# A change to a kernel

A Trainium2 kernel in raw Bass. Each change is traced through the code before it is run; then its result is given, and at the end why.

## The inputs

From the reference program:

~~~python
D_MODEL = 1024
BATCH = 1
SEQ = 128
DEPTH = 2
DEC_BATCH = 1
DEC_SEQ = 128
PAST_LEN = 128
GRID_W = 64
D_CONV = 512
N_HEADS = 8
HEAD_DIM = 64
V_DIM = 2 * HEAD_DIM
ATTN_W = N_HEADS * V_DIM
AXIS_DIM = HEAD_DIM // 2
ROPE_BASE = 10000.0
Q_BLOCK = 128
D_FF = 2816
N_EXPERTS = 8
TOP_K = 2
D_FF_EXPERT = 1408
N_DENSE = (DEPTH + 1) // 2
N_MOE = DEPTH // 2
ALPHA = (2 * DEPTH) ** 0.25
BETA = (8 * DEPTH) ** -0.25
LN_EPS = 1e-5
D_IN = 3 * D_CONV + 3 * ATTN_W + 2 * D_MODEL
IN_SPLITS = [D_CONV, 2 * D_CONV, 3 * D_CONV, 3 * D_CONV + ATTN_W, 3 * D_CONV + 2 * ATTN_W,
             3 * D_CONV + 3 * ATTN_W, 3 * D_CONV + 3 * ATTN_W + D_MODEL]
kernel_name = 'hybrid_diffusion_conv_diffattn_step'
_drawn_inputs = setup_inputs
def setup_inputs(seed: int = 0) -> dict:
    key = jax.random.key(seed)
    ks = iter(jax.random.split(key, 40))
    def nrm(shape, scale):
        return jax.random.normal(next(ks), shape, jnp.float32) * scale
    d = D_MODEL
    return {
        'x_prompt': nrm((BATCH, SEQ, d), 1.0),
        'x_sample': nrm((DEC_BATCH, DEC_SEQ, d), 1.0),
        'cache_k': nrm((DEC_BATCH, DEPTH, N_HEADS, PAST_LEN, V_DIM), 1.0),
        'cache_v': nrm((DEC_BATCH, DEPTH, N_HEADS, PAST_LEN, V_DIM), 1.0),
        'c': nrm((DEC_BATCH, d), 1.0),
        'c_ctx': nrm((d,), 1.0),
        'ln_in_g': 1.0 + nrm((d,), 0.02),
        'ln_in_b': nrm((d,), 0.02),
        'ada_w': nrm((DEPTH, d, 6 * d), 0.5 * d ** -0.5),
        'ada_b': nrm((DEPTH, 6 * d), 0.02),
        'w_in': nrm((DEPTH, d, D_IN), d ** -0.5),
        'conv_w': nrm((DEPTH, 3, D_CONV), 0.5),
        'conv_b': nrm((DEPTH, D_CONV), 0.02),
        'w_conv_out': nrm((DEPTH, D_CONV, d), D_CONV ** -0.5),
        'lam_q1': nrm((DEPTH, HEAD_DIM), 0.1),
        'lam_k1': nrm((DEPTH, HEAD_DIM), 0.1),
        'lam_q2': nrm((DEPTH, HEAD_DIM), 0.1),
        'lam_k2': nrm((DEPTH, HEAD_DIM), 0.1),
        'subln_g': 1.0 + nrm((DEPTH, V_DIM), 0.02),
        'w_attn_out': nrm((DEPTH, ATTN_W, d), ATTN_W ** -0.5),
        'w_out': nrm((DEPTH, d, d), BETA * d ** -0.5),
        'ln1_g': 1.0 + nrm((DEPTH, d), 0.02),
        'ln1_b': nrm((DEPTH, d), 0.02),
        'ln2_g': 1.0 + nrm((DEPTH, d), 0.02),
        'ln2_b': nrm((DEPTH, d), 0.02),
        'ffn_w_gate': nrm((N_DENSE, d, D_FF), d ** -0.5),
        'ffn_w_up': nrm((N_DENSE, d, D_FF), d ** -0.5),
        'ffn_w_down': nrm((N_DENSE, D_FF, d), BETA * D_FF ** -0.5),
        'moe_router': nrm((N_MOE, d, N_EXPERTS), d ** -0.5),
        'moe_w_gate': nrm((N_MOE, N_EXPERTS, d, D_FF_EXPERT), d ** -0.5),
        'moe_w_up': nrm((N_MOE, N_EXPERTS, d, D_FF_EXPERT), d ** -0.5),
        'moe_w_down': nrm((N_MOE, N_EXPERTS, D_FF_EXPERT, d), BETA * D_FF_EXPERT ** -0.5),
    }
def setup_inputs(seed=0):
    import zlib
    import numpy as np
    out = dict(_drawn_inputs(seed))
    spreads = {}
    factors = {'ln_in_b': 2.677,
     'conv_b': 31.312,
     'lam_q1': 7.013,
     'lam_k1': 8.0,
     'lam_q2': 6.765,
     'lam_k2': 8.0,
     'subln_g': 39.687,
     'ln_in_g': 2.774}
    for name, (base, spread) in spreads.items():
        noise = np.random.default_rng([zlib.crc32(name.encode()), seed]).standard_normal(out[name].shape)
        drawn = base * np.exp(spread * noise) if base else spread * noise
        out[name] = __import__('jax').numpy.asarray(drawn.astype(out[name].dtype))
    for name, factor in factors.items():
        out[name] = (out[name] * factor).astype(out[name].dtype)
    return out
~~~

## The kernel

This version passes the check below. Parts that the changes do not touch are left out, as marked.

~~~python
import math
from contextlib import ExitStack
import concourse.bass as bass
from concourse import mybir
F32 = mybir.dt.float32
F32R = mybir.dt.float32r
ALU = mybir.AluOpType
ACT = mybir.ActivationFunctionType
AX_X = mybir.AxisListType.X
P = 128
D = 1024
KD = D // P
T = 128
G = 2
DEPTH = 2
# ... lines 16 to 24 left out
COL = 512
D_IN = 6656
IN_BLOCKS = D_IN // COL
ADA_BLOCKS = 6 * D // COL
# ... lines 29 to 43 left out
B_GB, B_GC, B_U, B_Q, B_K, B_V, B_GCONV, B_GATTN = 0, 1, 2, 3, 5, 7, 9, 11
# ... lines 45 to 47 left out
def program(nc, a, out):
    with ExitStack() as ctx:
        def sb(name, shape, dt=F32):
            return ctx.enter_context(nc.sbuf_tensor(name, shape, dt))
        def sem(name):
            return ctx.enter_context(nc.semaphore(name))
# ... lines 54 to 56 left out
        xT_hi = sb("xT_hi", [P, KD, G, T], F32R)
        xT_lo = sb("xT_lo", [P, KD, G, T], F32R)
# ... lines 59 to 61 left out
        x = sb("x", [P, G, D])
# ... lines 63 to 65 left out
        ident = sb("ident", [P, P])
        ada_rows = sb("ada_rows", [P, 2, COL])
        pick = sb("pick", [P, G * QUAD])
        cond = sb("cond", [P, G, KD])
        cond_st = sb("cond_st", [P, KD, 32 + G * (QUAD - 1)])
        adaT = sb("adaT", [P, DEPTH, 6, KD, G])
        modA = sb("modA", [P, 2 * DEPTH, KD, G])
        modB = sb("modB", [P, 2 * DEPTH, KD, G])
# ... lines 74 to 90 left out
        r_raw = sb("r_raw", [P, KD, NE])
        r_hi = sb("r_hi", [P, KD, 66], F32R)
        r_lo = sb("r_lo", [P, KD, 66], F32R)
# ... lines 94 to 97 left out
        before = sb("before", [P, P])
# ... lines 99 to 108 left out
        bank = [ctx.enter_context(nc.psum_tensor(f"bank{i}", [P, COL], F32)) for i in range(8)]
        x_rows = nc.dram_tensor("x_rows", [(PASSES + 1) * P, D], F32, kind="Internal").ap()
        gate_rows = nc.dram_tensor("gate_rows", [2 * DEPTH, G, D], F32, kind="Internal").ap()
        y_rows = nc.dram_tensor("y_rows", [PASSES * P, D], F32, kind="Internal").ap()
        flat = work[:, :, :].rearrange("p b n -> p (b n)")
        xhat = flat[:, B_V * 1024:(B_V + 2) * 1024].rearrange("p (g d) -> p g d", g=G)
        modulated = flat[:, B_Q * 1024:(B_Q + 2) * 1024].rearrange("p (g k t) -> p g k t", g=G, k=KD)
        gate_bc = [[flat[:, b * 1024:(b + 1) * 1024] for b in bs] for bs in ((B_K, B_K + 1), (B_U, B_GATTN + 1))]
# ... lines 117 to 149 left out
        raw_in = [[sem(f"raw_in{i}_{u}") for u in range(2)] for i in range(SLOTS)]
        hi_done = sem("hi_done")
        lo_done = sem("lo_done")
        parts_free = sem("parts_free")
        in_out0 = sem("in_out0")
        in_out1 = sem("in_out1")
        ld_vec, ld_x, ld_small, ld_lam = sem("ld_vec"), sem("ld_x"), sem("ld_small"), sem("ld_lam")
        ld_c, ld_cache, ld_ln = sem("ld_c"), sem("ld_cache"), sem("ld_ln")
        stored, kv_kept = sem("stored"), sem("kv_kept")
        ident_ok, const_ok = sem("ident_ok"), sem("const_ok")
        pool_s, dve_s, act_s = sem("pool_s"), sem("dve_s"), sem("act_s")
        c_zero, c_t, silu_ok, cond_zero, ada_sum, ada_out = (
            sem(n) for n in ("c_zero", "c_t", "silu_ok", "cond_zero", "ada_sum", "ada_out"))
        vec_t, vec_ok = sem("vec_t"), sem("vec_ok")
        stats_ok, std_ok, nmr_ok, xhat_ok, x_ok = (sem(n) for n in ("stats_ok", "std_ok", "nmr_ok", "xhat_ok", "x_ok"))
        group_out = sem("group_out")
        ada_cols, ada_kept, coef_ok = sem("ada_cols"), sem("ada_kept"), sem("coef_ok")
        xhat_t, mod_act, mod_dve, mod_hi, mod_ok = (sem(n) for n in ("xhat_t", "mod_act", "mod_dve", "mod_hi", "mod_ok"))
        gcu_ok, conv_t, conv_f, conv_hi, conv_ok = (
            sem(n) for n in ("gcu_ok", "conv_t", "conv_f", "conv_hi", "conv_ok"))
        conv_out = sem("conv_out")
        lam_dot, lam_exp, roped = sem("lam_dot"), sem("lam_exp"), sem("roped")
        j_qk, j_qkT, j_s, j_max, j_exp, j_p, j_pT, j_pTc, j_o, j_oc, j_sq = (
            sem(n) for n in ("j_qk", "j_qkT", "j_s", "j_max", "j_exp", "j_p", "j_pT", "j_pTc", "j_o", "j_oc", "j_sq"))
# ... lines 174 to 180 stand in the diff
        y_ok, y_sent, y_kept, y_gated = (sem(n) for n in ("y_ok", "y_sent", "y_kept", "y_gated"))
        y_in = [[sem(f"y_in{i}_{g}") for g in range(G)] for i in range(2)]
        r_zero, r_parts, r_mm, r_row, r_col, r_max, r_exp = (
            sem(n) for n in ("r_zero", "r_parts", "r_mm", "r_row", "r_col", "r_max", "r_exp"))
        Q_LAYER = (IN_BLOCKS + 5) // SLOTS
        Q_EXPERT = PER_EXPERT // SLOTS
        turn0 = [0, Q_LAYER + DENSE_PARTS * Q_EXPERT]
        N_FIXED = (turn0[1] + Q_LAYER) * SLOTS
        TICKS = PARTS * IN_BLOCKS
        STEP0 = 2 * PARTS + 2
        LATE_GATE = 9
        GCU_AT = PARTS * LATE_GATE
        CONV_AT = [GCU_AT + 1 + 3 * c for c in range(KC)]
        def job_at(tick, behind):
            j = (tick - behind - STEP0) // 2
            return j if (tick - behind - STEP0) % 2 == 0 and 0 <= j < JOBS else None
        def conv_at(tick):
            return CONV_AT.index(tick) if tick in CONV_AT else None
        def quads(l):
            return (1, 2, 3) if l == 0 else (4, 5)
# ... lines 201 to 319 left out
        def _(pool):
# ... lines 321 to 327 left out
            then(pool.memset(ident[:, :], 0.0))
            then(pool.affine_select(out=ident[:, :], in_=ident[:, :], compare_op=ALU.not_equal, fill=1.0, base=0,
# ... lines 330 to 341 left out
            pool.dma_start(bias_rows[0:DEPTH * 6 * KD, :], a["ada_b"].rearrange("l (n p) -> (l n) p", p=P)).then_inc(ld_vec, 16)
# ... lines 343 to 348 left out
            for n, (g, b) in enumerate(((a["ln_in_g"], a["ln_in_b"]), (a["ln1_g"][0], a["ln1_b"][0]),
                                        (a["ln2_g"][0], a["ln2_b"][0]), (a["ln1_g"][1], a["ln1_b"][1]))):
                vec(V_LN + n * 16, g, KD)
                vec(V_LN + n * 16 + KD, b, KD)
# ... lines 353 to 371 left out
            def load_ln(n):
                g, b = [(a["ln_in_g"], a["ln_in_b"]), (a["ln1_g"][0], a["ln1_b"][0]), (a["ln2_g"][0], a["ln2_b"][0]),
                        (a["ln1_g"][1], a["ln1_b"][1]), (a["ln2_g"][1], a["ln2_b"][1])][n]
                pool.dma_start(ln_gb[n][:, 0, :], g.unsqueeze(0).to_broadcast([P, D])).then_inc(ld_ln, 16)
                pool.dma_start(ln_gb[n][:, 1, :], b.unsqueeze(0).to_broadcast([P, D])).then_inc(ld_ln, 16)
            def make_x(n):
                pool.wait_ge(ld_ln, 32 * (n + 1))
                for g in range(G):
                    pool.wait_ge(xhat_ok, G * n + g + 1)
                    then(pool.tensor_tensor(x[:, g, :], xhat[:, g, :], ln_gb[n][:, 0, :], ALU.mult))
                    then(pool.tensor_tensor(x[:, g, :], x[:, g, :], ln_gb[n][:, 1, :], ALU.add))
                pool.sem_inc(x_ok, 1)
            for l in range(DEPTH):
                if l:
                    pool.wait_ge(j_sq, JOBS * l)
                for i, name in enumerate(("lam_q1", "lam_k1", "lam_q2", "lam_k2")):
                    pool.dma_start(lamv[:, i, :], a[name][l].unsqueeze(0).to_broadcast([P, HD])).then_inc(ld_lam, 16)
                pool.wait_ge(in_out0, IN_BLOCKS * l + 1)
                if l == 0:
                    load_ln(0)
                pool.dma_start(cache[:, 0], a["cache_k"][0, l].rearrange("h t d -> t h d")).then_inc(ld_cache, 16)
                pool.dma_start(cache[:, 1], a["cache_v"][0, l].rearrange("h t d -> t h d")).then_inc(ld_cache, 16)
                make_x(2 * l)
                pool.wait_ge(in_out0, IN_BLOCKS * l + 6)
                for i, (b0, o) in enumerate(((B_K, out[2]), (B_V, out[3]))):
                    for half in range(2):
                        pool.dma_start(o[0, l, 4 * half:4 * half + 4].rearrange("h t d -> t h d"),
# ... lines 399 to 413 stand in the diff
                    make_x(1)
                    load_ln(2)
                    then(pool.memset(x_slot, 0.0))
                    for i in range(PASSES + 1):
                        pool.dma_start(x_rows[i * P:(i + 1) * P, :], x_slot).then_inc(rows_zero, 16)
                    for p in range(NE, PASSES):
                        pool.dma_start(y_rows[p * P:(p + 1) * P, :], x_slot).then_inc(rows_zero, 16)
                    pool.wait_ge(rows_zero, 16 * (PASSES + 1 + PASSES - NE))
                    rests(turn0[1], 0)
            pool.wait_ge(rows_ok, 1)
            for g in range(G):
                pool.wait_ge(xt_ok, 2 * g + 2)
                for i in range(2):
                    pool.indirect_dma_start(x_rows, bass.IndirectOffsetOnAxis(ap=row_no[:, i, g:g + 1], axis=0),
                                            tokens[:, g, :], None).then_inc(x_sent, 16)
            make_x(3)
            load_ln(4)
            pool.wait_ge(y_kept, 16)
            for g in range(G):
                for i in range(2):
                    pool.indirect_dma_start(best_y[i][:, g, :], None, y_rows,
# ... lines 435 to 439 left out
            pool.wait_ge(kv_kept, 64 * DEPTH)
        @block.scalar
        def _(act):
# ... lines 443 to 447 left out
            def hi(q, s, units=range(PARTS), kind=FULL):
                for unit in units:
# ... lines 450 to 455 left out
                    nc.scalar.activation(w_hi[:, unit, 0:n], raw[:, r, at:at + n], ACT.Copy).then_inc(hi_done, 1)
# ... lines 457 to 459 left out
            def ln_scale(n, g):
                act.wait_ge(nmr_ok, G * n + g + 1)
                if n % 2 == 1:
                    act.wait_ge(kv_kept, 64 * (n // 2 + 1))
                nc.scalar.activation(xhat[:, g, :], x[:, g, :], ACT.Identity, bias=nmr[:, g:g + 1], scale=rstd[:, g:g + 1])\
                    .then_inc(xhat_ok, 1)
            def modulate(n, g):
                act.wait_ge(xhat_t, G * n + g + 1)
                for k in range(4):
                    ins = nc.scalar.activation(modulated[:, g, k, :], bank[4 * g][:, k * T:(k + 1) * T], ACT.Identity,
                                               bias=modB[:, n, k, g:g + 1], scale=modA[:, n, k, g:g + 1])
                ins.then_inc(mod_act, 1)
                act.wait_ge(mod_act, G * n + g + 1)
                act.wait_ge(mod_dve, G * n + g + 1)
                nc.scalar.activation(xT_hi[:, :, g, :], modulated[:, g, :, :], ACT.Copy).then_inc(mod_hi, 1)
            def to_next(n, q):
                hi(q, 0, (0, 1))
                ln_std(n, 0)
                ln_scale(n, 0)
                hi(q, 0, (2,))
                act.wait_ge(coef_ok, n + 1)
                modulate(n, 0)
                hi(q, 0, (3,))
                ln_std(n, 1)
                ln_scale(n, 1)
                modulate(n, 1)
            def ada_copy(i):
                act.wait_ge(ada_sum, 2 * QUAD * (i + 1))
# ... lines 488 to 496 stand in the diff
                    ahead = j < PER_EXPERT - 1 or not last
                    if ahead:
                        hi(nq, ns, (0, 1), n)
                    if j in (2, 4, 6):
                        c = j // 2 - 1
                        k0, k1 = DOWN[c]
                        act.wait_ge(hT_t, ec * CHUNKS + (c + 1))
                        for g in range(G):
                            ins = nc.scalar.activation(hT_hi[:, k0:k1, g, :],
                                                       bank[2 + g][:, 0:(k1 - k0) * T].rearrange("p (k t) -> p k t", t=T),
                                                       ACT.Copy)
                        ins.then_inc(hT_hi_ok, 1)
                    if ahead:
                        hi(nq, ns, (2, 3), n)
                    if j in (0, 2, 4):
                        n = WIDE[j // 2]
                        multiplied(act, q + j // SLOTS, j % SLOTS)
                        for g in range(G):
                            ins = nc.scalar.activation(h[:, g, j // 2 * COL:j // 2 * COL + n], bank[g][:, 0:n], ACT.Silu)
                        ins.then_inc(g_silu, 1)
            def gathered(p):
                for i in range(2):
                    act.wait_ge(gx_t, p + 1)
                    nc.scalar.activation(xT_hi[:, 4 * i:4 * i + 4, 0, :], four(bank[i]), ACT.Copy).then_inc(gx_hi, 1)
            def one_pass(q, p, last):
                for j in range(PER_EXPERT):
                    nq, ns, n = q + (j + 1) // SLOTS, (j + 1) % SLOTS, (KINDS + [FULL])[j + 1]
                    ahead = j < PER_EXPERT - 1 or not last
                    if j in (3, 5, 7):
# ... lines 526 to 528 left out
                        nc.scalar.activation(hT_hi[:, k0:k1, 0, :], bank[4 + c % 2][:, 0:(k1 - k0) * T].rearrange("p (k t) -> p k t", t=T),
                                             ACT.Copy).then_inc(hT_hi_ok, 1)
# ... lines 531 to 534 left out
                    if j == 8:
                        act.wait_ge(y_sent, p * 16 + 16)
                        multiplied(act, q + j // SLOTS, j % SLOTS, 1)
                        nc.scalar.activation(y_slot[:, 0:COL], bank[6][:, :], ACT.Copy).then_inc(y_ok, 1)
                    if ahead:
                        hi(nq, ns, (2, 3), n)
                    if j == 8:
                        multiplied(act, q + j // SLOTS, j % SLOTS)
                        nc.scalar.activation(y_slot[:, COL:2 * COL], bank[7][:, :], ACT.Copy).then_inc(y_ok, 1)
# ... lines 544 to 548 left out
            act.dma_start(c_rows[0:KD, :], a["c_ctx"].rearrange("(n p) -> n p", p=P)).then_inc(ld_c, 16)
            act.dma_start(c_rows[KD:2 * KD, :], a["c"][0].rearrange("(n p) -> n p", p=P)).then_inc(ld_c, 16)
            act.wait_ge(c_t, 1)
            nc.scalar.activation(cond[:, :, :], bank[7][:, 0:2 * KD].rearrange("p (g k) -> p g k", g=G), ACT.Silu).then_inc(silu_ok, 1)
# ... lines 553 to 555 left out
            nc.scalar.activation(cond_st[:, :, at:at + G], cond[:, :, :].rearrange("p g k -> p k g"), ACT.Copy).then_inc(silu_ok, 1)
# ... lines 557 to 564 left out
            nc.scalar.activation(r_hi[:, :, 0:NE], r_raw[:, :, :], ACT.Copy).then_inc(r_parts, 1)
            for l in range(DEPTH):
# ... lines 567 to 572 left out
                def evacuated(pos):
                    b, banks = ORDER_IN[pos], in_banks(pos)
                    multiplied(act, *slot(l, pos))
                    if b < B_GCONV:
                        if b == B_V:
                            act.wait_ge(x_ok, 2 * l + 1)
                        nc.scalar.activation(blk(b, 0), banks[0][:, :], ACT.Copy).then_inc(in_out0, 1)
# ... lines 580 to 582 left out
                def conv_part(c):
                    act.wait_ge(conv_f, KC * l + c + 1)
                    nc.scalar.activation(hT_hi[:, c, :, :], conv_res(c), ACT.Copy).then_inc(conv_hi, 1)
                def qk_kept(j):
# ... lines 587 to 590 left out
                    nc.scalar.activation(qkT[:, j % 2, 0:n], bank[QK][:, 0:n], ACT.Copy).then_inc(j_qkT, 1)
# ... lines 592 to 610 left out
                def heads_turned(some):
                    for i in some:
                        act.wait_ge(oT_t, 4 * l + i + 1)
                        k0 = 4 - 4 * (i // 2)
                        nc.scalar.activation(hT_hi[:, k0:k0 + 4, i % 2, :], four(bank[i]), ACT.Copy,
                                             scale=sublng[:, l:l + 1]).then_inc(oT_hi, 1)
                def merged_turned(l, some):
                    for i in some:
                        act.wait_ge(m_t, 4 * l + i + 1)
                        nc.scalar.activation(xT_hi[:, 4 * (i // 2):4 * (i // 2) + 4, i % 2, :], four(bank[i]), ACT.Copy)\
# ... lines 621 to 626 left out
                        evacuated(pos)
                    hi(*slot(l, pos + 1), (unit,))
                    if quad_done(l, tick - 1) is not None:
                        ada_copy(quad_done(l, tick - 1))
                    if tick == STEP0 - 3:
                        act.wait_ge(lam_dot, l + 1)
                        nc.scalar.activation(lams[:, 2:4], lams[:, 0:2], ACT.Exp).then_inc(lam_exp, 1)
                    if job_at(tick, 1) is not None:
                        exponentials(job_at(tick, 1))
                    if job_at(tick, 5) is not None:
                        squares(job_at(tick, 5))
                    if tick == STEP0 + 2 * JOBS:
                        evacuated(LATE_GATE)
                    if conv_at(tick - 2) is not None:
                        conv_part(conv_at(tick - 2))
                    if tick == STEP0 + 2 * JOBS + 4:
                        for half in range(2):
                            heads_std(half)
                q0 = turn0[l] + IN_BLOCKS // SLOTS
                hi(q0, 2, (0, 1))
                heads_turned((0, 1))
# ... lines 648 to 661 stand in the diff
                    for e in range(DENSE_PARTS):
                        expert(q0 + e * Q_EXPERT, e, e + 1 == DENSE_PARTS)
                    nc.scalar.activation(sd[:, G:G + 1], eps_c[:, 0:1], ACT.Sqrt)
                    to_next(2, turn0[1])
                else:
                    act.wait_ge(r_max, 1)
                    for g in range(G):
                        ins = nc.scalar.activation(rt[:, 1, g, :], rt[:, 0, g, :], ACT.Exp, bias=rs[:, 0, g:g + 1],
                                                   accum_out=rs[:, 1, g:g + 1])
                    ins.then_inc(r_exp, 1)
                    for i in range(4):
                        act.wait_ge(xt_t, i + 1)
                        nc.scalar.activation(tokens[:, i // 2, i % 2 * COL:(i % 2 + 1) * COL], bank[4 + i][:, :], ACT.Copy)\
                            .then_inc(xt_ok, 1)
                    act.sem_inc(y_sent, 16)
                    gathered(0)
                    act.wait_ge(plan_ok, 1)
                    last_pass = act.value_load(plan[0:1, 0:1], min_val=NE - 1, max_val=PASSES - 1)
                    with act.Fori(0, last_pass) as p:
                        one_pass(p * Q_EXPERT + q0, p, False)
                    one_pass(last_pass * Q_EXPERT + q0, last_pass, True)
                    for g in range(G):
                        act.wait_ge(y_in[0][g], 16)
                        nc.scalar.activation(best_y[0][:, g, :], best_y[0][:, g, :], ACT.Copy, scale=rs[:, 3, g:g + 1]).then_inc(y_gated, 1)
# ... lines 686 to 689 left out
        def _(dve):
# ... lines 691 to 709 left out
            def scales(n, g):
                dve.wait_ge(std_ok, G * n + g + 1)
                then(V.reciprocal(rstd[:, g:g + 1], sd[:, g:g + 1]))
                V.scalar_tensor_tensor(out=nmr[:, g:g + 1], in0=mv[:, g, 0:1], scalar=-1.0, in1=rstd[:, g:g + 1],
                                       op0=ALU.mult, op1=ALU.mult).then_inc(nmr_ok, 1)
            def rests_by_pool(q, s):
                dve.wait_ge(lo_done, q * (PARTS * SLOTS) + (PARTS * s + PARTS))
            def layer_norm(n):
                for g in range(G):
                    statistics(g)
                for g in range(G):
                    scales(n, g)
            def modulate(n, g):
                dve.wait_ge(xhat_t, G * n + g + 1)
                for k in range(4, KD):
                    ins = V.tensor_scalar(modulated[:, g, k, :], bank[4 * g + 1][:, (k - 4) * T:(k - 3) * T],
                                          modA[:, n, k, g:g + 1], modB[:, n, k, g:g + 1], ALU.mult, ALU.add)
                ins.then_inc(mod_dve, 1)
            def modulated_rests(n, g):
                dve.wait_ge(mod_hi, G * n + g + 1)
# ... lines 730 to 736 stand in the diff
                def add(g):
                    then(V.scalar_tensor_tensor(out=x[:, g, :], in0=x[:, g, :], scalar=ALPHA, in1=gate_bc[n % 2][g],
                                                op0=ALU.mult, op1=ALU.add))
                dve.wait_ge(group_out, 2 * n + 1)
                gated(0, 0)
                dve.wait_ge(group_out, 2 * n + 2)
                then(gated(0, 1))
                dve.wait_ge(x_ok, n + 1)
                add(0)
                statistics(0)
                multiplied(dve, q, 2, 1)
                gated(1, 0)
                scales(n + 1, 0)
                multiplied(dve, q, 2)
                then(gated(1, 1))
                add(1)
                modulate(n + 1, 0)
                modulated_rests(n + 1, 0)
                statistics(1)
                scales(n + 1, 1)
# ... lines 757 to 783 left out
            def route():
                E = lambda i: rt[:, i, :, :]
                B = lambda i: rs[:, i, :].unsqueeze(2).to_broadcast([P, G, NE])
# ... lines 787 to 795 left out
                far = iota[:, :].unsqueeze(1).to_broadcast([P, G, NE])
# ... lines 797 to 812 left out
            def places():
# ... lines 814 to 826 left out
                then(V.tensor_tensor(E(3), E(3), off.unsqueeze(1).to_broadcast([P, G, NE]), ALU.mult))
                then(V.scalar_tensor_tensor(out=E(3), in0=iota[:, :].unsqueeze(1).to_broadcast([P, G, NE]), scalar=float(P), in1=E(3),
# ... lines 829 to 849 left out
                                    xT_hi[:, 4 * i:4 * i + 4, 0, :].bitcast(F32), ALU.subtract).then_inc(gx_ok, 1)
            def one_pass(q, p, last):
                for j in range(PER_EXPERT):
                    nq, ns, n = q + (j + 1) // SLOTS, (j + 1) % SLOTS, (KINDS + [FULL])[j + 1]
                    ahead = j < PER_EXPERT - 1 or not last
                    if j in (3, 5, 7):
                        c = (j - 3) // 2
                        k0, k1 = DOWN[c]
                        dve.wait_ge(hT_hi_ok, (p + DENSE_PARTS) * CHUNKS + (c + 1))
                        V.tensor_tensor(hT_lo[:, k0:k1, 0, :], bank[4 + c % 2][:, 0:(k1 - k0) * T].rearrange("p (k t) -> p k t", t=T),
                                        hT_hi[:, k0:k1, 0, :].bitcast(F32), ALU.subtract).then_inc(hT_ok, 1)
                    if ahead:
                        lo(nq, ns, (0, 1), n)
                    if j == 7 and not last:
                        gathered(p + 1)
                    if ahead:
                        lo(nq, ns, (2, 3), n)
                    if j in (1, 3, 5):
                        c, n = j // 2, WIDE[j // 2]
                        multiplied(dve, q + j // SLOTS, j % SLOTS)
                        dve.wait_ge(g_silu, (p + DENSE_PARTS) * CHUNKS + (c + 1))
# ... lines 871 to 877 stand in the diff
                    dve.wait_ge(y_gated, g + 1)
                    then(V.scalar_tensor_tensor(out=best_y[0][:, g, :], in0=best_y[1][:, g, :], scalar=rs[:, 4, g:g + 1],
                                                in1=best_y[0][:, g, :], op0=ALU.mult, op1=ALU.add))
                    then(V.tensor_tensor(gate_bc[n % 2][g], gate_bc[n % 2][g], best_y[0][:, g, :], ALU.mult))
                    then(V.scalar_tensor_tensor(out=x[:, g, :], in0=x[:, g, :], scalar=ALPHA, in1=gate_bc[n % 2][g],
                                                op0=ALU.mult, op1=ALU.add))
                    statistics(g)
                    scales(n + 1, g)
            def rotated(b):
                v = blk(b, 1).rearrange("p (m c h i) -> p m c h i", c=2, h=2, i=16)
                x1, x2 = v[:, :, :, 0, :], v[:, :, :, 1, :]
                t4 = [rope_t[:, i * 256:(i + 1) * 256].rearrange("p (m c i) -> p m c i", c=2, i=16) for i in range(4)]
                cos = rope[:, 0, :].rearrange("p (c i) -> p c i", c=2).unsqueeze(1).to_broadcast([P, 8, 2, 16])
                sin = rope[:, 1, :].rearrange("p (c i) -> p c i", c=2).unsqueeze(1).to_broadcast([P, 8, 2, 16])
                return x1, x2, t4, cos, sin
            def rotate_products(b):
                x1, x2, t4, cos, sin = rotated(b)
                V.tensor_tensor(t4[0], x1, cos, ALU.mult)
                V.tensor_tensor(t4[1], x2, sin, ALU.mult)
                V.tensor_tensor(t4[2], x1, sin, ALU.mult)
                then(V.tensor_tensor(t4[3], x2, cos, ALU.mult))
# ... lines 899 to 906 left out
            def ada_keep(i, cols):
                v = 2 * (i % 3)
                bias = biasT[:, 16 * i:16 * (i + 1)].rearrange("p (b c) -> p b c", b=QUAD).unsqueeze(3).to_broadcast([P, QUAD, 4, G])
                then(V.tensor_tensor(adaT[:, i // 3, v:v + 2, :, :].rearrange("p v (h c) g -> p (v h) c g", h=2),
                                     cols.rearrange("p (c b g) -> p b c g", b=QUAD, g=G), bias, ALU.add))
                dve.sem_inc(ada_kept, 1)
# ... lines 913 to 919 left out
            def coefficients(n):
                l, i, ln = n // 2, n % 2, V_LN + n * 2 * KD
                ln_g = vecT[:, ln:ln + KD].unsqueeze(2).to_broadcast([P, KD, G])
                ln_b = vecT[:, ln + KD:ln + 2 * KD].unsqueeze(2).to_broadcast([P, KD, G])
                V.scalar_tensor_tensor(out=modA[:, n], in0=adaT[:, l, 3 * i + 1], scalar=1.0, in1=ln_g, op0=ALU.add, op1=ALU.mult)
                then(V.scalar_tensor_tensor(out=modB[:, n], in0=adaT[:, l, 3 * i + 1], scalar=1.0, in1=ln_b, op0=ALU.add,
                                            op1=ALU.mult))
                then(V.tensor_tensor(modB[:, n], modB[:, n], adaT[:, l, 3 * i], ALU.add))
                dve.sem_inc(coef_ok, 1)
            coefficients(0)
            for l in range(DEPTH):
# ... lines 931 to 975 left out
                def heads_scaled(half):
# ... lines 977 to 980 left out
                    V.tensor_tensor(o, o, ors[:, at].unsqueeze(2).to_broadcast([P, 8, VD]), ALU.mult).then_inc(on_ok, 1)
# ... lines 982 to 1061 left out
                def merge(half):
# ... lines 1063 to 1066 left out
                    V.tensor_tensor(work[:, B_GCONV + half, :], work[:, B_GCONV + half, :], work[:, B_GATTN + half, :], ALU.add)\
                        .then_inc(merged, 1)
# ... lines 1069 to 1108 left out
        def _(pe):
# ... lines 1110 to 1117 left out
            def first_block(q, outs, n, norm):
                for g, o in enumerate(outs):
                    pe.wait_ge(mod_ok, G * norm + g + 1)
                    for unit in range(PARTS):
# ... lines 1122 to 1125 left out
                        for k in range(2):
                            kk = 2 * unit + k
                            ins = mm3(o, xT_hi[:, kk, g, :], xT_lo[:, kk, g, :], part(w_hi, unit, k, n),
                                      part(w_lo, unit, k, n), kk == 0, kk == KD - 1)
                        if g == G - 1:
                            ins.then_inc(parts_free, 1)
            def columns(q, s, units, outs, n):
                for unit in units:
                    unit_ready(q, s, unit)
                    for k in range(2):
                        kk = 2 * unit + k
                        for g, o in enumerate(outs):
                            ins = mm3(o, xT_hi[:, kk, g, :], xT_lo[:, kk, g, :], part(w_hi, unit, k, n),
                                      part(w_lo, unit, k, n), kk == 0, kk == KD - 1)
# ... lines 1140 to 1156 left out
                first = cut((1, k1 - k0), 0)[1]
                for g in range(G):
                    for unit in range(PARTS):
                        if g == 0:
                            unit_ready(q, s, unit)
                        c0, c1 = (k0, k0 + first) if unit % 2 == 0 else (k0 + first, k1)
                        for k in range(c0, c1):
                            ins = mm3(ACC[g][unit // 2][:, :], lhs_hi[:, k, g, :], lhs_lo[:, k, g, :],
                                      part(w_hi, unit, k - c0, COL), part(w_lo, unit, k - c0, COL), False, k == k1 - 1)
                        if g == G - 1:
                            ins.then_inc(parts_free, 1)
                        elif unit % 2 == 1:
                            ins.then_inc(group_out, 1)
            def transpose_xhat(n, g):
                pe.wait_ge(xhat_ok, G * n + g + 1)
                for k in range(KD):
                    ins = pe.transpose(bank[4 * g + k // 4][:, (k % 4) * T:(k % 4 + 1) * T],
                                       xhat[:, g, k * P:(k + 1) * P], ident[:, :])
                ins.then_inc(xhat_t, 1)
            idle_hi, idle_lo = (w[:, :, :].rearrange("p k e -> p (k e)") for w in (r_hi, r_lo))
# ... lines 1177 to 1187 stand in the diff
                    k0, k1 = DOWN[c]
                    pe.wait_ge(h_ok, ec * CHUNKS + (c + 1))
                    for g in range(G):
                        for k in range(k0, k1):
                            ins = pe.transpose(bank[2 + g][:, (k - k0) * T:(k - k0 + 1) * T], h[:, g, k * P:(k + 1) * P],
                                               ident[:, :])
                    ins.then_inc(hT_t, 1)
                for j in range(2 * CHUNKS):
                    jq, js, c = q + j // SLOTS, j % SLOTS, j // 2
                    n = WIDE[c]
                    if j % 2 == 0:
                        if c:
                            pe.wait_ge(g_silu, ec * CHUNKS + c)
                        outs = [bank[g][:, 0:n] for g in range(G)]
                        if j == 0 and norm is not None:
                            first_block(jq, outs, n, norm)
                            continue
                        columns(jq, js, (0, 1), outs, n)
                        if c:
                            transpose_h(c - 1)
# ... lines 1208 to 1223 left out
            def gather(p):
                pe.wait_ge(x_in, p * 16 + 16)
                for k in range(KD):
                    ins = pe.transpose(bank[k // 4][:, (k % 4) * T:(k % 4 + 1) * T], x_slot[:, k * P:(k + 1) * P], ident[:, :])
                ins.then_inc(gx_t, 1)
            def one_pass(q, p, first, last):
                hc = (p + DENSE_PARTS) * CHUNKS
                def transpose_h(c):
                    k0, k1 = DOWN[c]
                    pe.wait_ge(h_ok, hc + (c + 1))
                    for k in range(k0, k1):
                        ins = pe.transpose(bank[4 + c % 2][:, (k - k0) * T:(k - k0 + 1) * T], h[:, 0, k * P:(k + 1) * P], ident[:, :])
# ... lines 1236 to 1264 left out
            pe.transpose(bank[7][:, 0:P], c_rows, ident[:, :]).then_inc(c_t, 1)
# ... lines 1266 to 1278 left out
            def ada_turn(i, cols):
                pe.wait_ge(ada_out, i + 1)
                n = G * QUAD
                for c in range(4):
                    ins = pe.matmul(cols[:, c * n:(c + 1) * n], ada_rows[:, i % 2, c * P:(c + 1) * P], pick[:, :], start=True, stop=True)
# ... lines 1284 to 1287 left out
            pe.transpose(bank[6][:, 0:P], vec_rows, ident[:, :])
            pe.transpose(bank[6][:, P:2 * P], bias_rows, ident[:, :]).then_inc(vec_t, 1)
# ... lines 1290 to 1294 left out
            for l in range(DEPTH):
# ... lines 1296 to 1300 left out
                def conv_transposes(c):
# ... lines 1302 to 1306 left out
                    for i, b in enumerate((B_GB, B_GC)):
                        for g in range(G):
                            ins = pe.transpose(bank[ADA][:, (2 * i + g) * T:(2 * i + g + 1) * T],
                                               work[:, b, g * COL + c * P:g * COL + (c + 1) * P], ident[:, :])
                    ins.then_inc(conv_t, 1)
                def qk_turned(j):
# ... lines 1313 to 1321 left out
                    pe.transpose(o[:, 0:T], head(B_Q, j), ident[:, :])
                    ins = pe.transpose(o[:, T:2 * T], head(B_K, j), ident[:, :])
                    if keys(j) > T:
                        ins = pe.transpose(o[:, 2 * T:3 * T], cache[:, 0, head_of(j), :], ident[:, :])
# ... lines 1326 to 1333 left out
                def p_turned(j):
# ... lines 1335 to 1337 left out
                    for k in range(keys(j) // T):
                        ins = pe.transpose(bank[PO][:, k * T:(k + 1) * T], p_buf[:, j % 2, k * T:(k + 1) * T], ident[:, :])
# ... lines 1340 to 1350 left out
                for pos in range(IN_BLOCKS):
# ... lines 1352 to 1359 left out
                    for unit in range(PARTS):
# ... lines 1361 to 1367 left out
                        if quad_turned(l, tick) is not None:
                            i = quad_turned(l, tick)
                            pe.wait_ge(j_exp, JOBS * l + min((tick - STEP0) // 2, JOBS))
                            ada_turn(i, bank[SCORES[0]][:, 0:4 * G * QUAD])
                        columns(*slot(l, pos), (unit,), outs, COL)
                        if job_at(tick, 0) is not None:
                            if quad_turned(l, tick) is not None:
                                pe.wait_ge(ada_kept, quad_turned(l, tick) + 1)
                            scored(job_at(tick, 0))
                        if half_at(l, tick) is not None:
                            ada_half(half_at(l, tick))
                        if conv_at(tick) is not None:
                            conv_transposes(conv_at(tick))
                q0 = turn0[l] + IN_BLOCKS // SLOTS
                def turn_heads(some):
                    for i in some:
                        pe.wait_ge(on_ok, 2 * l + i // 2 + 1)
                        for k in range(4):
                            ins = pe.transpose(bank[i][:, k * T:(k + 1) * T], head(B_Q, 4 * i + k), ident[:, :])
                        ins.then_inc(oT_t, 1)
                def turn_merged(some):
# ... lines 1389 to 1395 stand in the diff
                        ins.then_inc(m_t, 1)
                pe.wait_ge(in_out0, IN_BLOCKS * (l + 1) - 1)
                pe.wait_ge(in_out1, IN_BLOCKS * (l + 1) - 1)
                pe.wait_ge(conv_ok, KC * (l + 1))
                pe.wait_ge(j_oc, JOBS * (l + 1))
                for unit in rows(q0, 1, ACC, hT_hi, hT_lo, 0, 4, True, True):
                    if unit == 1:
                        pe.wait_ge(in_out0, IN_BLOCKS * (l + 1))
                        pe.wait_ge(in_out1, IN_BLOCKS * (l + 1))
                        turn_heads((0, 1))
                turn_heads((2, 3))
                pe.wait_ge(oT_ok, 4 * l + 2)
                pe.wait_ge(conv_out, 2 * l + 1)
                for unit in rows(q0, 2, ACC, hT_hi, hT_lo, 4, 8, True, False):
# ... lines 1410 to 1416 stand in the diff
                pe.wait_ge(m_ok, 4 * l + 2)
                for unit in rows(q0 + 1, 1, ACC, xT_hi, xT_lo, 0, 4, True, False):
# ... lines 1419 to 1428 stand in the diff
                idle_products(IDLE_BEHIND)
                if l:
                    transpose_xhat(2 * l + 1, 1)
                if l == 0:
                    for e in range(DENSE_PARTS):
                        expert(q0 + e * Q_EXPERT, e, e == 0, e == DENSE_PARTS - 1, None if e else 1)
                else:
                    pe.wait_ge(r_parts, 2)
                    pe.wait_ge(mod_ok, G * 4)
                    for k in range(KD):
                        x_hi, x_lo = (w[:, k, :, :].rearrange("p g t -> p (g t)") for w in (xT_hi, xT_lo))
                        pe.matmul(bank[2][0:66, 0:G * T], r_hi[:, k, :], x_hi, start=k == 0, stop=False)
                        pe.matmul(bank[2][0:66, 0:G * T], r_lo[:, k, :], x_hi, start=False, stop=False)
                        ins = pe.matmul(bank[2][0:66, 0:G * T], r_hi[:, k, :], x_lo, start=False, stop=k == KD - 1)
                    ins.then_inc(r_mm, 1)
                    pe.wait_ge(r_row, 1)
                    for g in range(G):
                        ins = pe.matmul(bank[3][:, g * NE:(g + 1) * NE], logits[:, g * T:(g + 1) * T], ident[0:NE, 0:NE],
                                        start=True, stop=True)
                    ins.then_inc(r_col, 1)
                    for g in range(G):
                        for k in range(KD):
                            ins = pe.transpose(bank[4 + 2 * g + k // 4][:, (k % 4) * T:(k % 4 + 1) * T], modulated[:, g, k, :],
                                               ident[:, :])
# ... lines 1453 to 1471 left out
_OUTS = [(1, T, D), (1, T, D), (1, DEPTH, HEADS, T, VD), (1, DEPTH, HEADS, T, VD)]
# ... lines 1473 to 1494 left out
~~~

## The check

Each version is built for the chip and then run in the instruction-level simulator with its race detector on. The run must end, and the outputs must be finite and agree with the reference within bounds. A version can fail by a data race, a semaphore race, a deadlock, NaN or inf, wrong values, a read of memory that it has not written, or a refusal by the build. The simulator fills memory that was never written with NaN and refuses most reads of bytes that still belong to an earlier tile. The race detector takes semaphore waits and drains, with what follows from them, as order. Queue order serves between TensorE's matmuls and transposes, except in the row-tile case below; on another engine it does not order a compute instruction's write after an earlier compute instruction's read, whatever the distance. It also counts as data races, when nothing orders them, two engines on one PSUM bank and 32-partition quadrant, reads included; two matmuls from different row tiles of one tiling mode into one bank and quadrant; and two Pool instructions in which different Q7 cores both read or both write the same 16 partitions, the cores being counted from each operand's start partition. A wait on an engine's compute instruction covers its earlier compute instructions. Most reads of SBUF or PSUM bytes last written under another tensor's name are refused, padding included.

## Change 1, to the kernel above

~~~diff
--- before.py
+++ after.py
@@ -174,7 +174,8 @@
         j_s0 = sem("j_s0")
         osd_ok, on_ok, oT_t, oT_hi, oT_ok = (sem(n) for n in ("osd_ok", "on_ok", "oT_t", "oT_hi", "oT_ok"))
         merged, m_t, m_hi, m_ok = (sem(n) for n in ("merged", "m_t", "m_hi", "m_ok"))
-        gate_t, gate_row, gate_kept, gate_in = sem("gate_t"), sem("gate_row"), sem("gate_kept"), sem("gate_in")
+        gate_t, gate_row, gate_kept = sem("gate_t"), sem("gate_row"), sem("gate_kept")
+        gate_in = [sem("gate_in0"), sem("gate_in1")]
         g_silu, h_ok, hT_t, hT_hi_ok, hT_ok = (sem(n) for n in ("g_silu", "h_ok", "hT_t", "hT_hi_ok", "hT_ok"))
         xt_t, xt_ok, mask_ok, pos_mm, plan_ok, rows_ok = (sem(n) for n in ("xt_t", "xt_ok", "mask_ok", "pos_mm", "plan_ok", "rows_ok"))
         rows_zero, x_sent, x_in, gx_t, gx_hi, gx_ok = (sem(n) for n in ("rows_zero", "x_sent", "x_in", "gx_t", "gx_hi", "gx_ok"))
@@ -399,15 +400,16 @@
                                        blk(b0 + half, 0).rearrange("p (h d) -> p h d", h=4)).then_inc(kv_kept, 16)
                 pool.wait_ge(conv_t, KC * (l + 1))
                 load_ln(2 * l + 1)
+                pool.wait_ge(gate_row, l + 1)
+                pool.dma_start(gate_rows[2 * l:2 * l + 2].rearrange("n g (k d) -> k n g d", d=P),
+                               ada_rows[0:KD, 0, :].rearrange("k (n g d) -> k n g d", n=2, d=P)).then_inc(gate_kept, 16)
+                pool.wait_ge(gate_kept, 16 * (l + 1))
+                pool.wait_ge(kv_kept, 64 * (l + 1))
                 for n in (2 * l, 2 * l + 1):
-                    pool.wait_ge(gate_row, n + 1)
-                    if n == 2 * l:
-                        pool.wait_ge(kv_kept, 64 * (l + 1))
-                    pool.dma_start(gate_rows[n].rearrange("g (k d) -> k g d", d=P),
-                                   ada_rows[0:KD, n % 2, 0:G * P].rearrange("k (g d) -> k g d", d=P)).then_inc(gate_kept, 16)
-                    pool.wait_ge(gate_kept, 16 * (n + 1))
+                    if n % 2:
+                        pool.wait_ge(merged, 2 * l + 2)
                     for g in range(G):
-                        pool.dma_start(gate_bc[n % 2][g], gate_rows[n, g:g + 1, :].to_broadcast([P, D])).then_inc(gate_in, 16)
+                        pool.dma_start(gate_bc[n % 2][g], gate_rows[n, g:g + 1, :].to_broadcast([P, D])).then_inc(gate_in[n % 2], 16)
                 rests(turn0[l] + Q_LAYER, 0)
                 if l == 0:
                     pool.wait_ge(h_ok, 1)
@@ -488,9 +490,9 @@
                 if i >= 2:
                     act.wait_ge(ada_kept, i - 1)
                 nc.scalar.activation(ada_rows[:, i % 2, :], bank[ADA][:, :], ACT.Copy).then_inc(ada_out, 1)
-            def gate_in_rows(n):
-                act.wait_ge(gate_t, n + 1)
-                nc.scalar.activation(ada_rows[0:KD, n % 2, 0:G * P], bank[0][0:KD, 0:G * P], ACT.Copy).then_inc(gate_row, 1)
+            def gates_in_rows(l):
+                act.wait_ge(gate_t, l + 1)
+                nc.scalar.activation(ada_rows[0:KD, 0, :], bank[0][0:KD, :], ACT.Copy).then_inc(gate_row, 1)
             def expert(q, ec, last):
                 for j in range(PER_EXPERT):
                     nq, ns, n = q + (j + 1) // SLOTS, (j + 1) % SLOTS, (KINDS + [FULL])[j + 1]
@@ -648,14 +650,13 @@
                 hi(q0, 2, (2, 3))
                 heads_turned((2, 3))
                 hi(q0 + 1, 0)
-                gate_in_rows(2 * l)
+                gates_in_rows(l)
                 hi(q0 + 1, 1, (0, 1, 2))
                 merged_turned(l, (0, 1))
                 hi(q0 + 1, 1, (3,))
                 hi(q0 + 1, 2, (0, 1))
                 merged_turned(l, (2, 3))
                 hi(q0 + 1, 2, (2, 3))
-                gate_in_rows(2 * l + 1)
                 q0 += 2
                 to_next(2 * l + 1, q0)
                 if l == 0:
@@ -730,7 +731,7 @@
                 V.tensor_tensor(xT_lo[:, :, g, :], modulated[:, g, :, :], xT_hi[:, :, g, :].bitcast(F32), ALU.subtract)\
                     .then_inc(mod_ok, 1)
             def residual_norm(n, q):
-                dve.wait_ge(gate_in, 16 * G * (n + 1))
+                dve.wait_ge(gate_in[n % 2], 16 * G * (n // 2 + 1))
                 def gated(g, half):
                     bc = gate_bc[n % 2][g][:, half * COL:(half + 1) * COL]
                     return V.tensor_tensor(bc, bank[4 + 2 * g + half][:, :], bc, ALU.mult)
@@ -871,7 +872,7 @@
                         hc = h[:, 0, c * COL:c * COL + n]
                         V.tensor_tensor(hc, hc, bank[2 + c % 2][:, 0:n], ALU.mult).then_inc(h_ok, 1)
             def expert_residual_norm(n):
-                dve.wait_ge(gate_in, 16 * G * (n + 1))
+                dve.wait_ge(gate_in[n % 2], 16 * G * (n // 2 + 1))
                 dve.wait_ge(x_ok, n + 1)
                 for g in range(G):
                     dve.wait_ge(y_in[1][g], 16)
@@ -1177,11 +1178,12 @@
             def idle_products(n):
                 for i in range(n):
                     pe.matmul(bank[2][:, :], idle_lo[:, 0:P], idle_hi[:, 0:COL], start=i == 0, stop=i == n - 1)
-            def gate_turned(n):
-                pe.wait_ge(ada_kept, (4, 4, 6, 6)[n])
-                for g in range(G):
-                    ins = pe.matmul(bank[0][0:KD, g * P:(g + 1) * P], adaT[:, n // 2, 2 + 3 * (n % 2), :, g], ident[:, :],
-                                    start=True, stop=True)
+            def gates_turned(l):
+                pe.wait_ge(ada_kept, (4, 6)[l])
+                for i in range(2):
+                    for g in range(G):
+                        ins = pe.matmul(bank[0][0:KD, (G * i + g) * P:(G * i + g + 1) * P], adaT[:, l, 2 + 3 * i, :, g], ident[:, :],
+                                        start=True, stop=True)
                 ins.then_inc(gate_t, 1)
             def expert(q, ec, start, last, norm):
                 def transpose_h(c):
@@ -1389,7 +1391,7 @@
                     for i in some:
                         pe.wait_ge(merged, 2 * l + i // 2 + 1)
                         if i == 0:
-                            pe.wait_ge(gate_row, 2 * l + 1)
+                            pe.wait_ge(gate_row, l + 1)
                         for k in range(4):
                             ins = pe.transpose(bank[i][:, k * T:(k + 1) * T],
                                                work[:, B_GCONV + i // 2, (i % 2) * COL + k * P:(i % 2) * COL + (k + 1) * P], ident[:, :])
@@ -1410,7 +1412,7 @@
                     if unit == 1:
                         pe.wait_ge(conv_out, 2 * l + 2)
                 pe.wait_ge(oT_ok, 4 * l + 4)
-                gate_turned(2 * l)
+                gates_turned(l)
                 for unit in rows(q0 + 1, 0, ACC, hT_hi, hT_lo, 0, 4, False, True):
                     if unit == 2:
                         turn_merged((0, 1))
@@ -1419,10 +1421,8 @@
                     if unit == 1:
                         turn_merged((2, 3))
                 pe.wait_ge(m_ok, 4 * l + 4)
-                gate_turned(2 * l + 1)
                 rows_by_group(q0 + 1, 2, xT_hi, xT_lo, 4, 8)
                 q0 += 2
-                pe.wait_ge(gate_row, 2 * l + 2)
                 pe.wait_ge(r_parts, 2)
                 idle_products(IDLE_BEFORE)
                 transpose_xhat(2 * l + 1, 0)
~~~

### Trace

**Step 1. The diff, hunk by hunk.**
- Semaphores: `gate_in` becomes a list of two; the other gate semaphores stay single.
- Pool: one DMA per layer moves `ada_rows[0:KD, 0, :]` to `gate_rows[2l:2l+2]`; the four broadcasts follow, with `merged` awaited before the odd pair.
- ACT: `gates_in_rows(l)` copies all 512 columns of `bank[0][0:KD]` into row 0 of `ada_rows`; the later call for 2l+1 is gone.
- DVE: both residual norms wait on `gate_in[n % 2]`.
- PE: `gates_turned(l)` does four matmuls into bank 0; `turn_merged` waits `gate_row >= l+1`; the second turn and the `gate_row >= 2l+2` wait are gone.

**Step 2. Matmuls into bank 0.** The columns are `(G * i + g) * P`, so i,g = 0,0 / 0,1 / 1,0 / 1,1 give 0, 128, 256 and 384. The last ends at 512, exactly one 2 KiB bank. Each has `start=True`. Does a later start destroy an earlier result? The Trainium skill's PSUM page says that `first_mm` clears bits and not data, and no product here accumulates onto another. All four keep their values. The operand `adaT[:, l, 2 + 3 * i, :, g]` is [128, 8] with a stride of 2 in one partition row, and the index is 2 or 5, inside 6. The output is 8 partitions from 0, which is legal.

**Step 3. Is adaT complete for both gates this early?** `ada_keep(i)` writes `adaT[:, i // 3, v:v + 2]` with v = 2(i % 3). Layer 0, index 2 comes from i=1 and index 5 from i=2, so three quads are needed and the wait is for 4. Layer 1 uses i=4 (2,3) and i=5 (4,5), so six are needed and the wait is `(4, 6)[1]` = 6. Since `ada_kept` counts one per quad, index 5 is ready at the earlier point too.

**Step 4. Bank 0 before and after.** Before, `turn_heads` put i=0 in bank 0, read by ACT (`oT_hi`) and evidently by DVE (`oT_ok`). PE passes `pe.wait_ge(oT_ok, 4 * l + 4)` just ahead of `gates_turned(l)`. After, `turn_merged((0, 1))` overwrites bank 0 at i=0, behind `gate_row >= l+1`. In layer 0 that is 1 and in layer 1 it is 2, and ACT makes exactly one increment per layer. The concurrent `rows` products go to ACC, whose banks `residual_norm` reads as 4 to 7, so ACT's read of bank 0 meets no PE write.

**Step 5. What did the removed PE wait protect?** It held `idle_products` (bank 2) and `transpose_xhat(2l+1, 0)` (banks 0 and 1) behind the second ACT copy from bank 0, which no longer exists. The remaining readers of banks 0 to 3 are the merged-turn reads by ACT and DVE. `pe.wait_ge(m_ok, 4 * l + 4)` comes before `rows_by_group`, and DVE's `m_ok` is the completion that follows the hi copies of that turn. The DVE lines for it are left out, but that same wait already allowed the old second turn to overwrite bank 0. The r_hi and r_lo reads keep `r_parts >= 2`.

**Step 6. ada_rows row 0.** The last user in layer 0 is quad 2, written by ACT and read by `ada_turn(2)` on PE. ACT writes the gates after `gate_t`, which is on a later PE matmul, so that read is complete. Quad 3 uses row 1, untouched now. In layer 1 `ada_copy(4)` rewrites row 0. Is the layer-0 DMA read of the row finished? Pool waits `gate_kept >= 16` before issuing the broadcasts, DVE waits `gate_in[0] >= 32` in `residual_norm(0)`, and ACT's `ln_scale(1, g)` waits `nmr_ok` from DVE. The chain reaches ACT before layer 1. In layer 1 quad 4 is read by PE before its `gate_t`, so the write is ordered there as well.

**Step 7. The combined DMA.** The source is [8, 2, 2, 128] from eight partitions, 512 contiguous floats each. The destination is k stride 128, n stride 2048, g stride 1024, d stride 1: the same shape. ACT filled columns n·256 + g·128 + d, with PE's i as n. Row `gate_rows[2l+n, g, k*128+d]` therefore receives gate n of group g. PE puts chunk k on output partition k and d on the column through `ident`. The order agrees. All partitions come through dim 0. The full count of 16 is awaited before the DRAM rows are read; layer 1 awaits 32.

**Step 8. Even broadcasts.** They overwrite blocks 5 and 6. The key output DMAs are covered by `kv_kept >= 64 * (l + 1)`, which now stands before the loop. PE's head transposes of K precede `gate_t` on the queue, and `gate_row` follows it. DVE's rotation of K precedes those transposes. Nothing was lost by moving the `kv_kept` wait below the row DMA, because that DMA touches neither K nor V.

**Step 9. Odd broadcasts, the earlier write.** They overwrite `B_U` (block 2) and `B_GATTN + 1` (block 12). Previously they sat behind `gate_row >= 2l+2`, after ACT's second merged turn. Now the guard is `merged >= 2l+2`. DVE's `merge(1)` reads block 12 in the very instruction that increments `merged`; the count is two per layer, giving 2 and then 4. A DMA may therefore not start before that read completes. Could something still read block 12 or 2 afterwards? `turn_merged` reads `B_GCONV + i // 2`, blocks 9 and 10. `modulated` is blocks 3 and 4, and `xhat` 7 and 8. Block 12's ACT writes precede `in_out0` and `in_out1`, which PE awaits before the heads turn. For block 2, the gated convolution input and any convolution result end in `conv_ok`, awaited by PE before the first `rows`, whose product DVE merges. The body of the convolution is left out; its DVE accesses are earlier on the queue in any case, and PE's conv transposes read `B_GB` and `B_GC`.

**Step 10. gate_in counts.** Each list entry gets two DMAs per layer, 32. `residual_norm(0)` waits 32 on entry 0, n=1 waits 32 on entry 1, n=2 waits 64 on entry 0, n=3 waits 64 on entry 1. Could increments from the odd pair satisfy the even wait, now that both may be in flight? With separate semaphores they cannot. Layer 1 increments follow `gate_row >= 2`, far behind both layer-0 waits through the layer's dataflow. Each target is the full sum of everything issued.

**Step 11. Deadlock.** Pool's new wait on `merged >= 2l+2` is met earlier than the old `gate_row >= 2l+2`, since that needed `m_t` for i=2,3, which itself needed `merged`. Pool reaches `rests(turn0[l] + Q_LAYER, 0)` no later than before. The inner waits of `rests` are left out. `gates_in_rows(l)` stands where the first gate copy stood, and PE's `gate_t` is ahead of `turn_merged`, so no cycle forms. `MAX` targets agree: `gate_t` 1 and 2, `gate_row` 1 and 2.

**Step 12. Correction to step 11 and weighing.** "MAX targets" there means only the highest awaited values. No fault was found. The riskiest new access is the early odd broadcast over block 12; `pool.wait_ge(merged, 2 * l + 2)` closes it, paired with the increment on the `ALU.add` in `merge`. Second is the reuse of row 0 in `ada_rows`, closed by the `gate_kept` and `gate_in[0]` chain. The remaining doubt lies in the unseen users of block 2 and in the unseen body of `rests`. The forecast is that this version passes.

Verdict before the run: it passes the check (chance of passing: 88 in 100).

### Result

The version passed the check. It also gave the right result on a Trainium2 chip.

## Why change 1 passed

A near version failed with a semaphore race:

~~~text
SemaphoreRace: DVE (I-3290) waits for semaphore $180 gate_in >= 32, which can be met by Pool (I-864) (incremented it to 16), Pool (I-865) (incremented it to 32) and also by Pool (I-867) (incremented it to 48), Pool (I-868) (incremented it to 64): on hardware the wait may pass after either.
~~~

From that version to this one:

~~~diff
--- before.py
+++ after.py
@@ -175,5 +175,6 @@
         osd_ok, on_ok, oT_t, oT_hi, oT_ok = (sem(n) for n in ("osd_ok", "on_ok", "oT_t", "oT_hi", "oT_ok"))
         merged, m_t, m_hi, m_ok = (sem(n) for n in ("merged", "m_t", "m_hi", "m_ok"))
-        gate_t, gate_row, gate_kept, gate_in = sem("gate_t"), sem("gate_row"), sem("gate_kept"), sem("gate_in")
+        gate_t, gate_row, gate_kept = sem("gate_t"), sem("gate_row"), sem("gate_kept")
+        gate_in = [sem("gate_in0"), sem("gate_in1")]
         g_silu, h_ok, hT_t, hT_hi_ok, hT_ok = (sem(n) for n in ("g_silu", "h_ok", "hT_t", "hT_hi_ok", "hT_ok"))
         xt_t, xt_ok, mask_ok, pos_mm, plan_ok, rows_ok = (sem(n) for n in ("xt_t", "xt_ok", "mask_ok", "pos_mm", "plan_ok", "rows_ok"))
@@ -409,5 +410,5 @@
                         pool.wait_ge(merged, 2 * l + 2)
                     for g in range(G):
-                        pool.dma_start(gate_bc[n % 2][g], gate_rows[n, g:g + 1, :].to_broadcast([P, D])).then_inc(gate_in, 16)
+                        pool.dma_start(gate_bc[n % 2][g], gate_rows[n, g:g + 1, :].to_broadcast([P, D])).then_inc(gate_in[n % 2], 16)
                 rests(turn0[l] + Q_LAYER, 0)
                 if l == 0:
@@ -731,5 +732,5 @@
                     .then_inc(mod_ok, 1)
             def residual_norm(n, q):
-                dve.wait_ge(gate_in, 16 * G * (n + 1))
+                dve.wait_ge(gate_in[n % 2], 16 * G * (n // 2 + 1))
                 def gated(g, half):
                     bc = gate_bc[n % 2][g][:, half * COL:(half + 1) * COL]
@@ -872,5 +873,5 @@
                         V.tensor_tensor(hc, hc, bank[2 + c % 2][:, 0:n], ALU.mult).then_inc(h_ok, 1)
             def expert_residual_norm(n):
-                dve.wait_ge(gate_in, 16 * G * (n + 1))
+                dve.wait_ge(gate_in[n % 2], 16 * G * (n // 2 + 1))
                 dve.wait_ge(x_ok, n + 1)
                 for g in range(G):
~~~

The easiest place to break was the count that tells DVE the even gates have landed. All four broadcasts of a layer are now issued with only a `merged` wait between the pairs, so they can be in flight together. In the near version they shared one `gate_in`. The message says the wait for 32 can be met by I-864 and I-865 and also by I-867 and I-868, likely the even and odd pairs of layer 0.

The DMA page of the Trainium skill gives the rule: 16 engines finish independently, and two DMAs in flight on one semaphore can fill each other's count. `residual_norm(0)` could then read `gate_bc[0]` too early. Here `.then_inc(gate_in[n % 2], 16)` and `16 * G * (n // 2 + 1)` give each pair its own count: 32 in layer 0, 64 in layer 1.

The kernel before the change had one `gate_in` too. What protected it was likely the second row DMA and its `pool.wait_ge(gate_kept, 16 * (n + 1))` between the pairs: its increments are strongly ordered writes on all 16 engines, behind the even broadcasts. Merging the row DMAs removed that wait.

The bytes of the odd targets, blocks 2 and 12, are guarded by `pool.wait_ge(merged, 2 * l + 2)`. A run without that wait: not run.

The trace in hindsight. The forecast was right. Step 10 decided it: it asked whether the odd pair could satisfy the even wait and closed that with the separate semaphores and the sums 32, 32, 64, 64, which recount correctly. It did not name the removed `gate_kept` wait between the pairs, which likely kept the single semaphore safe before. Step 9's account of who writes block 12, its convolution accesses to block 2, the `m_ok` increments in step 5 and the body of `rests` in step 11 rested on left-out lines. The pass settles the doubts about block 2 and `rests` for the simulator, and the chip run gave the right result.

To carry over. When merging DMAs removes a completion wait that stood between two groups of DMAs on one semaphore, check whether a wait for the first group's count can now be met by the second group, and, if it can, cure that, for example with its own semaphore for each group in flight or with a completion wait between the groups again.
